# RMS-norm statistics for the feed-forward entry: earlier sum reduction and an early Silu activation on the Scalar engine

A Trainium2 kernel in raw Bass, reviewed for correctness before it was run.

## The reference

~~~python
import jax, jax.numpy as jnp
from jax import lax
import numpy as np
D_MODEL = 2048
BATCH = 1
SEQ = 256
DEPTH = 1
CHUNK = 64
HEAD_DIM = 64
A_Q_HEADS = D_MODEL // 2 // HEAD_DIM
A_KV_HEADS = A_Q_HEADS // 8
A_GROUP = A_Q_HEADS // A_KV_HEADS
A_WINDOW = 128
A_WINDOW_CHUNKS = A_WINDOW // CHUNK
B_HEADS = D_MODEL // 2 // HEAD_DIM
B_LEFT_CHUNKS = 8
B_REL_CLIP = 256
T5_BUCKETS = 32
T5_MAX_DIST = 128
D_FF = -(-8 * D_MODEL // (3 * 256)) * 256
A_QW = A_Q_HEADS * HEAD_DIM
A_KVW = A_KV_HEADS * HEAD_DIM
B_W = B_HEADS * HEAD_DIM
IN_COLS = A_QW + 2 * A_KVW + 3 * B_W + 2 * D_MODEL
EPS = 1e-6
NEG = -1e30
kernel_name = 'hybrid_swa_sink_chunk_relbias_block'
def rms_norm(x, g):
    xf = x.astype(jnp.float32)
    y = xf * lax.rsqrt(jnp.mean(xf * xf, axis=-1, keepdims=True) + EPS)
    return (y * g.astype(jnp.float32)).astype(x.dtype)
def chunk_band(t, n_left):
    nc = t.shape[1]
    pad = [(0, 0)] * t.ndim
    pad[1] = (n_left, 0)
    tp = jnp.pad(t, pad)
    return jnp.concatenate([tp[:, s:s + nc] for s in range(n_left + 1)], axis=2)
def band_valid(n_chunks, n_left):
    c = jnp.arange(n_chunks)[:, None]
    j = jnp.arange((n_left + 1) * CHUNK)[None, :]
    return (c - n_left) * CHUNK + j >= 0
def band_rel(n_left):
    i = np.arange(CHUNK)[:, None]
    j = np.arange((n_left + 1) * CHUNK)[None, :]
    return j - n_left * CHUNK - i
def t5_bucket(rel):
    nb = T5_BUCKETS // 2
    max_exact = nb // 2
    ret = (rel > 0).astype(np.int32) * nb
    n = np.abs(rel)
    large = max_exact + (np.log(np.maximum(n, 1) / max_exact) / np.log(T5_MAX_DIST / max_exact) * (nb - max_exact)).astype(np.int32)
    large = np.minimum(large, nb - 1)
    return (ret + np.where(n < max_exact, n, large)).astype(np.int32)
def mixer_a(q, k, v, q_g, k_g, sink, t5_bias):
    b, s, _ = q.shape
    nc = s // CHUNK
    n_left = A_WINDOW_CHUNKS - 1
    q = rms_norm(q.reshape(b, s, A_Q_HEADS, HEAD_DIM), q_g).reshape(b, nc, CHUNK, A_KV_HEADS, A_GROUP, HEAD_DIM)
    k = rms_norm(k.reshape(b, s, A_KV_HEADS, HEAD_DIM), k_g).reshape(b, nc, CHUNK, A_KV_HEADS, HEAD_DIM)
    v = v.reshape(b, nc, CHUNK, A_KV_HEADS, HEAD_DIM)
    k_band = chunk_band(k, n_left)
    v_band = chunk_band(v, n_left)
    logits = jnp.einsum('bcqhgd,bckhd->bhgcqk', q, k_band).astype(jnp.float32) * HEAD_DIM ** -0.5
    bucket = t5_bucket(band_rel(n_left))
    bias = t5_bias.astype(jnp.float32)[bucket]
    bias = jnp.transpose(bias, (2, 0, 1)).reshape(A_KV_HEADS, A_GROUP, 1, CHUNK, -1)
    valid = band_valid(nc, n_left)[:, None, :]
    logits = jnp.where(valid, logits + bias, NEG)
    sink_logit = jnp.broadcast_to(sink.astype(jnp.float32).reshape(A_KV_HEADS, A_GROUP, 1, 1, 1), logits.shape[:-1] + (1,))
    probs = jax.nn.softmax(jnp.concatenate([logits, sink_logit], axis=-1), axis=-1)[..., :-1]
    o = jnp.einsum('bhgcqk,bckhd->bcqhgd', probs.astype(v_band.dtype), v_band)
    return o.reshape(b, s, A_QW)
def mixer_b(q, k, v, q_g, k_g, rel_bias):
    b, s, _ = q.shape
    nc = s // CHUNK
    n_left = B_LEFT_CHUNKS
    q = rms_norm(q.reshape(b, s, B_HEADS, HEAD_DIM), q_g).reshape(b, nc, CHUNK, B_HEADS, HEAD_DIM)
    k = rms_norm(k.reshape(b, s, B_HEADS, HEAD_DIM), k_g).reshape(b, nc, CHUNK, B_HEADS, HEAD_DIM)
    v = v.reshape(b, nc, CHUNK, B_HEADS, HEAD_DIM)
    k_band = chunk_band(k, n_left)
    v_band = chunk_band(v, n_left)
    logits = jnp.einsum('bcqhd,bckhd->bhcqk', q, k_band).astype(jnp.float32) * HEAD_DIM ** -0.5
    idx = np.clip(band_rel(n_left), -B_REL_CLIP, B_REL_CLIP) + B_REL_CLIP
    bias = rel_bias.astype(jnp.float32)[:, idx][:, None]
    valid = band_valid(nc, n_left)[:, None, :]
    logits = jnp.where(valid, logits + bias, NEG)
    probs = jax.nn.softmax(logits, axis=-1)
    o = jnp.einsum('bhcqk,bckhd->bcqhd', probs.astype(v_band.dtype), v_band)
    return o.reshape(b, s, B_W)
def setup_inputs(seed: int = 0) -> dict:
    key = jax.random.key(seed)
    ks = jax.random.split(key, 17)
    def nrm(k, shape, scale):
        return jax.random.normal(k, shape, jnp.float32) * scale
    return {
        'x': nrm(ks[0], (BATCH, SEQ, D_MODEL), 1.0),
        'norm_mix_g': 1.0 + nrm(ks[1], (DEPTH, D_MODEL), 0.02),
        'w_in': nrm(ks[2], (DEPTH, D_MODEL, IN_COLS), D_MODEL ** -0.5),
        'q_norm_a': 1.0 + nrm(ks[3], (DEPTH, HEAD_DIM), 0.02),
        'k_norm_a': 1.0 + nrm(ks[4], (DEPTH, HEAD_DIM), 0.02),
        'sink_a': nrm(ks[5], (DEPTH, A_Q_HEADS), 1.0),
        't5_bias': nrm(ks[6], (T5_BUCKETS, A_Q_HEADS), 0.3),
        'q_norm_b': 1.0 + nrm(ks[7], (DEPTH, HEAD_DIM), 0.02),
        'k_norm_b': 1.0 + nrm(ks[8], (DEPTH, HEAD_DIM), 0.02),
        'rel_bias_b': nrm(ks[9], (DEPTH, B_HEADS, 2 * B_REL_CLIP + 1), 0.3),
        'w_branch_a': nrm(ks[10], (DEPTH, A_QW, D_MODEL), A_QW ** -0.5),
        'w_branch_b': nrm(ks[11], (DEPTH, B_W, D_MODEL), B_W ** -0.5),
        'w_out': nrm(ks[12], (DEPTH, D_MODEL, D_MODEL), D_MODEL ** -0.5),
        'norm_ffn_g': 1.0 + nrm(ks[13], (DEPTH, D_MODEL), 0.02),
        'w_ffn_gate': nrm(ks[14], (DEPTH, D_MODEL, D_FF), D_MODEL ** -0.5),
        'w_ffn_up': nrm(ks[15], (DEPTH, D_MODEL, D_FF), D_MODEL ** -0.5),
        'w_ffn_down': nrm(ks[16], (DEPTH, D_FF, D_MODEL), D_FF ** -0.5),
    }
def reference(x, norm_mix_g, w_in, q_norm_a, k_norm_a, sink_a, t5_bias, q_norm_b, k_norm_b, rel_bias_b, w_branch_a, w_branch_b, w_out, norm_ffn_g, w_ffn_gate, w_ffn_up, w_ffn_down):
    sizes = (A_QW, A_KVW, A_KVW, B_W, B_W, B_W, D_MODEL, D_MODEL)
    offsets = np.cumsum(sizes)[:-1].tolist()
    h = x
    for l in range(DEPTH):
        xn = rms_norm(h, norm_mix_g[l])
        proj = xn @ w_in[l]
        q_a, k_a, v_a, q_b, k_b, v_b, g_a, g_b = jnp.split(proj, offsets, axis=-1)
        o_a = mixer_a(q_a, k_a, v_a, q_norm_a[l], k_norm_a[l], sink_a[l], t5_bias)
        o_b = mixer_b(q_b, k_b, v_b, q_norm_b[l], k_norm_b[l], rel_bias_b[l])
        merged = jax.nn.sigmoid(g_a) * (o_a @ w_branch_a[l]) + jax.nn.sigmoid(g_b) * (o_b @ w_branch_b[l])
        h = h + merged @ w_out[l]
        hn = rms_norm(h, norm_ffn_g[l])
        h = h + (jax.nn.silu(hn @ w_ffn_gate[l]) * (hn @ w_ffn_up[l])) @ w_ffn_down[l]
    return h
_drawn_inputs = setup_inputs
def setup_inputs(seed=0):
    import zlib
    import numpy as np
    out = dict(_drawn_inputs(seed))
    spreads = {}
    factors = {'norm_mix_g': 8.0,
     'q_norm_a': 8.0,
     'k_norm_a': 8.0,
     'sink_a': 8.0,
     'q_norm_b': 8.0,
     'k_norm_b': 8.0,
     'norm_ffn_g': 3.788}
    for name, (base, spread) in spreads.items():
        noise = np.random.default_rng([zlib.crc32(name.encode()), seed]).standard_normal(out[name].shape)
        drawn = base * np.exp(spread * noise) if base else spread * noise
        out[name] = __import__('jax').numpy.asarray(drawn.astype(out[name].dtype))
    for name, factor in factors.items():
        out[name] = (out[name] * factor).astype(out[name].dtype)
    return out
~~~

## The kernel before

This version passed the check below.

Parts that the change does not touch are left out, as marked.

~~~python
from contextlib import ExitStack
import numpy as np
import concourse.bass as bass
from concourse import mybir
F32 = mybir.dt.float32
F32R = mybir.dt.float32r
ACT = mybir.ActivationFunctionType
ALU = mybir.AluOpType
AX = mybir.AxisListType
P = 128
COLS = 512
GROUP = COLS // P
HD = 64
PIECE_KT = 2
CHUNK_KT = 4
RAW_SLOTS = 4
SPLIT_SLOTS = 4
BIAS_SLOTS = 4
FF_BLOCKS = 4
UNIT_KT = 4
UNIT = UNIT_KT * COLS
HI_SLOTS = 4
LO_SLOTS = 3
QUAD_SLOTS = 6
EPS = 1e-6
NEG = -1e30
REL = 384
SPINS = (6, 6, 12, 4)
ORIGIN = 255
# ... lines 30 to 112 left out
class Panel:
# ... lines 114 to 120 left out
    def add_products(self):
        for name, raw in (("M1", "11"), ("M5", "11"), ("M6", "11"), ("M2", "21"), ("M7", "12"), ("M3", "22"),
                          ("M4", "21")):
            self.add_unit(name, raw, 0)
        rest = self.kts // UNIT_KT - 2
# ... lines 126 to 132 left out
    def a_done(self):
        return self.index("M2", "N0", "N1")
    @property
    def b_done(self):
        return self.index("M4", "N0", "N1")
    @property
    def c_done(self):
# ... lines 140 to 144 left out
FIRST_ORDER = ("O0", "O1", "M1", "O2", "M5", "O3", "M6", "M2", "M7", "N0", "M3", "N1", "M4")
ORDER = ("M1", "N2-", "M5", "N3-", "M6", "M2", "M7", "N0", "M3", "N1", "M4")
SHORT_ORDER = ("M1", "N2-", "M5", "N3-", "M6", "M2", "M7", "M3", "M4", "N0")
# ... lines 148 to 189 left out
def plan_loads(units, first_free):
# ... lines 191 to 200 left out
    def last_use(load):
        p = load.panel
        return {"11": lambda: p.unit["M4"].index - 0.5, "12": lambda: p.unit["M7"].index,
                "22": lambda: p.index("M3", "M7"), "21": lambda: p.unit["M4"].index}.get(
                    load.name, lambda: p.unit[load.name].index)()
    for load in loads:
# ... lines 207 to 215 left out
def build(nc, x, norm_mix_g, w_in, q_norm_a, k_norm_a, sink_a, t5_bias, q_norm_b, k_norm_b, rel_bias_b,
          w_branch_a, w_branch_b, w_out, norm_ffn_g, w_ffn_gate, w_ffn_up, w_ffn_down, onehot, out):
    _, S, D = x.shape
    T = S // P
    KT = D // P
    NB = D // COLS
    QA, QB = w_branch_a.shape[1], w_branch_b.shape[1]
    KVA = (w_in.shape[2] - QA - 3 * QB - 2 * D) // 2
    HA = QA // HD
    KVH = KVA // HD
    PAIRS = QA // P
    NATT = 2 * PAIRS
    NH = COLS // HD
    NG = 2 * KT + 4
    HP = P // 2
    assert T == 2 and KVA == P and QA == QB and HA == t5_bias.shape[1] and S == 4 * HD
    jobs, segments = plan(D, QA, KVA, QB)
    PIECES = jobs[-1].piece0 + jobs[-1].pieces
    last_out, panels = plan_panels(KT, w_ffn_gate.shape[2] // COLS, NB, PIECES)
    units = [u for panel in panels for u in panel.order]
    loads = plan_loads(units, [PIECES - 2 * RAW_SLOTS + 2 * slot + 2 for slot in range(RAW_SLOTS)] + [0, 1])
    SETS = 2 + max(j.set for j in jobs if j.set is not None)
    FIRST_OUT = next(j.piece0 for j in jobs if j.kind == "out")
# ... lines 239 to 242 left out
    with ExitStack() as ctx:
# ... lines 244 to 248 left out
        def at(name, shape, dt, offset):
            return nc.alloc_sbuf_tensor_at(name, shape, dt, offset=offset)
        def sb(name, shape, dt=F32):
            return at(name, shape, dt, take(int(np.prod(shape[1:])) * 4))
        def sem(name):
            return ctx.enter_context(nc.semaphore(name))
        o_raw = take(RAW_SLOTS * CHUNK_KT * COLS * 4)
        raw = at("raw", [P, RAW_SLOTS, CHUNK_KT * COLS], F32, o_raw)
        o_oT_hi = take(KT * S * 4)
        oT_hi = at("oT_hi", [P, KT, S], F32R, o_oT_hi)
        o_w_hi = take(SPLIT_SLOTS * PIECE_KT * COLS * 4)
        w_hi = at("w_hi", [P, SPLIT_SLOTS, PIECE_KT * COLS], F32R, o_w_hi)
        o_oT_lo = take(KT * S * 4)
        oT_lo = at("oT_lo", [P, KT, S], F32R, o_oT_lo)
        o_w_lo = take(SPLIT_SLOTS * PIECE_KT * COLS * 4)
        w_lo = at("w_lo", [P, SPLIT_SLOTS, PIECE_KT * COLS], F32R, o_w_lo)
        quad = [at(f"quad{i}", [P, UNIT], F32, o_raw + i * UNIT * 4) for i in range(QUAD_SLOTS - 1)]
        quad.append(at(f"quad{QUAD_SLOTS - 1}", [P, UNIT], F32, o_oT_lo))
        u_hi = [at(f"u_hi{i}", [P, UNIT], F32R, o_w_hi + (i - 1) * UNIT * 4) for i in range(HI_SLOTS - 1)]
        u_lo = [at(f"u_lo{i}", [P, UNIT], F32R, o_w_lo + (i - 1) * UNIT * 4) for i in range(LO_SLOTS)]
        assert o_raw + (QUAD_SLOTS - 1) * UNIT * 4 <= o_w_hi - UNIT * 4 and o_oT_lo + UNIT * 4 <= o_w_lo - UNIT * 4
        o_xT_hi = take(KT * S * 4)
        o_xT_lo = take(KT * S * 4)
        xT_hi = at("xT_hi", [P, KT, S], F32R, o_xT_hi)
        xT_lo = at("xT_lo", [P, KT, S], F32R, o_xT_lo)
        x21 = at("x21", [P, KT, S], F32, o_xT_hi)[:, 0:GROUP, P:2 * P]
        m5 = at("m5", [P, KT, S], F32, o_xT_hi)[:, 0:GROUP, P:2 * P]
        f21 = at("f21", [P, KT, S], F32, o_xT_lo)[:, 0:GROUP, P:2 * P]
        o_att = take(2 * KT * S * 4)
        qT = at("qT", [P, 3 * PAIRS, S], F32, o_att)
        kT_a = at("kT_a", [P, KVH, S], F32, o_att + 3 * PAIRS * S * 4)
        mT_hi = at("mT_hi", [P, KT, S], F32R, o_att)
        mT_lo = at("mT_lo", [P, KT, S], F32R, o_att + KT * S * 4)
        squares = at("squares", [P, T, D], F32, o_att)
        fT_hi = at("fT_hi", [P, KT, S], F32R, o_att)
        fT_lo = at("fT_lo", [P, KT, S], F32R, o_att + KT * S * 4)
        o_v = take(T * (QB + KVA) * 4)
        v_b = at("v_b", [P, T, QB], F32, o_v)
        v_a = at("v_a", [P, T, KVA], F32, o_v + T * QB * 4)
        t5_hot = at("t5_hot", [t5_bias.shape[0], REL], F32, o_v)
        table_sb = at("table_sb", [HA, REL], F32, o_v + REL * 4)
        g_rows = at("g_rows", [NG - KT, P], F32, o_v + 2 * REL * 4)
        bias = sb("bias", [P, BIAS_SLOTS, 2, 2 * P])
        h = at("h", [P, T, D], F32, o_v)
        fs_hi = at("fs_hi", [P, 4, COLS], F32R, o_v)
        fs_lo = at("fs_lo", [P, 4, COLS], F32R, o_v + 4 * COLS * 4)
        fs = at("fs", [P, 4, COLS], F32, o_v + 4 * COLS * 4)
        o_gate = take(T * D * 4)
        x_rows = at("x_rows", [P, T, D], F32, o_gate)
        gate_a = at("gate_a", [P, T, D], F32, o_gate)
        xs_hi = at("xs_hi", [P, 4, COLS], F32R, o_gate)
        xs_lo = at("xs_lo", [P, 4, COLS], F32R, o_gate + 4 * COLS * 4)
        xs = at("xs", [P, 4, COLS], F32, o_gate + 4 * COLS * 4)
        part = at("part", [P, T, 2 * COLS], F32, o_gate)
        o_stage = take(4 * 2 * 3 * P * 4)
        prob = at("prob", [P, 2, 2, 3 * P], F32, o_stage)
        probT = at("probT", [P, 2, 2, 3 * P], F32, o_stage + 2 * 2 * 3 * P * 4)
        side_a = at("side_a", [P, T, COLS], F32, o_stage)
        side_b = at("side_b", [P, T, COLS], F32, o_stage + T * COLS * 4)
        staged = at("staged", [P, T, COLS], F32, o_stage + 2 * T * COLS * 4)
        evac = at("evac", [P, T, COLS], F32, o_stage)
        u_hi.append(at(f"u_hi{HI_SLOTS - 1}", [P, UNIT], F32R, o_stage + T * COLS * 4))
        ident = sb("ident", [P, P])
        mix_rows = sb("mix_rows", [KT, P])
        g_col = sb("g_col", [P, NG])
        gq = sb("gq", [P, 2])
        sink = sb("sink", [P, HA])
        t5 = sb("t5", [t5_bias.shape[0], HA])
        minus_half = sb("minus_half", [P, T * NH])
        x_ss = sb("x_ss", [P, T])
        x_ms = sb("x_ms", [P, T])
        x_rs = sb("x_rs", [P, T])
        h_ss = sb("h_ss", [P, T, NB])
        h_sum = sb("h_sum", [P, T])
        h_ms = sb("h_ms", [P, T])
        h_rs = sb("h_rs", [P, T])
        q_ss = sb("q_ss", [P, T * NH])
        q_ms = sb("q_ms", [P, T * NH])
        q_rs = sb("q_rs", [P, T * NH])
        top_logit = sb("top_logit", [P, 2, 4])
        minus_top = sb("minus_top", [P, 2, 4])
        row_sum = sb("row_sum", [P, 2, 4])
        sink_gap = sb("sink_gap", [P, 2, 4])
        sink_exp = sb("sink_exp", [P, 2, 4])
        denom = sb("denom", [P, 2, 4])
        inv = sb("inv", [P, 2, 4])
        assert top[0] <= nc.sbuf_usable_end
        table = nc.dram_tensor("bias_table_a", [HA, REL], F32, kind="Internal").ap()
        bank = [ctx.enter_context(nc.psum_tensor(f"bank{i}", [P, COLS], F32)) for i in range(8)]
        S_BANK, T_BANK = 4, 6
        first_landed = [sem(f"first_landed{i}") for i in range(KT // PIECE_KT)]
        landed = [sem(f"landed{i}") for i in range(RAW_SLOTS)]
        hi_ready = sem("hi_ready")
        lo_ready = sem("lo_ready")
        piece_used = sem("piece_used")
        x_landed = [sem(f"x_landed{i}") for i in range(KT // PIECE_KT)]
        mix_landed = sem("mix_landed")
        g_landed = sem("g_landed")
        sink_landed = sem("sink_landed")
        t5_landed = sem("t5_landed")
        table_stored = sem("table_stored")
        bias_landed = [sem(f"bias_landed{i}") for i in range(BIAS_SLOTS)]
        h_landed = sem("h_landed")
        ident_ready = sem("ident_ready")
        masks_ready = sem("masks_ready")
        g_turned = sem("g_turned")
        g_ready = sem("g_ready")
        table_made = sem("table_made")
        table_copied = sem("table_copied")
        pool_step = sem("pool_step")
        dve_step = sem("dve_step")
        x_ss_ready = sem("x_ss_ready")
        x_rs_ready = sem("x_rs_ready")
        h_ss_ready = sem("h_ss_ready")
        h_sum_ready = sem("h_sum_ready")
        h_rs_ready = sem("h_rs_ready")
        x_turned = sem("x_turned")
        x_hi_ready = sem("x_hi_ready")
        scaled_ready = sem("scaled_ready")
        scaled_hi = sem("scaled_hi")
        xT_ready = sem("xT_ready")
        heads_ready = sem("heads_ready")
        q_ss_ready = sem("q_ss_ready")
        q_rs_ready = sem("q_rs_ready")
        heads_normed = sem("heads_normed")
        turned = sem("turned")
        qk_ready = sem("qk_ready")
        v_ready = sem("v_ready")
        scores_ready = sem("scores_ready")
        scores_read = sem("scores_read")
        top_ready = sem("top_ready")
        exp_ready = sem("exp_ready")
        prob_ready = sem("prob_ready")
        prob_turned = sem("prob_turned")
        probT_ready0 = sem("probT_ready0")
        probT_ready1 = sem("probT_ready1")
        o_summed = sem("o_summed")
        o_hi = sem("o_hi")
        o_ready = sem("o_ready")
        ga_ready = sem("ga_ready")
        ga_open = sem("ga_open")
        gb_open = sem("gb_open")
        branch_a_gated = sem("branch_a_gated")
        branch_b_gated = sem("branch_b_gated")
        merged = sem("merged")
        rows_hi = sem("rows_hi")
        mT_ready = sem("mT_ready")
        fT_ready = sem("fT_ready")
        quad_landed = [sem(f"quad_landed{i}") for i in range(QUAD_SLOTS)]
        sum_ready = sem("sum_ready")
        a_summed = sem("a_summed")
# ... lines 400 to 575 left out
        def _(pool):
# ... lines 577 to 606 left out
            def store_h(n):
                cs = columns_of(n)
                pool.wait_ge(h_ready, n + 1)
                pool.dma_start(out_view[:, :, cs], h[:, :, cs]).then_inc(h_stored, 16)
            for n in range(NB - 1):
                store_h(n)
            def sum_q(panel):
# ... lines 614 to 622 left out
            for panel in panels:
                sum_q(panel)
                if panel.n == 0:
                    store_h(NB - 1)
                    pool.wait_ge(h_sum_ready, 1)
                    rsqrt(h_rs[:], h_ms[:], h_sum[:], D, T, h_rs_ready)
                    pool.wait_ge(h_stored, 16 * NB)
                if panel.prev is not None and panel.prev.kind == "down":
                    add_out(panel.prev, 0)
                    add_out(panel.prev, 1)
        @block.scalar
        def _(act):
            A = nc.scalar.activation
# ... lines 636 to 685 left out
            def follow(j, k):
# ... lines 687 to 706 left out
                if j.kind == "gb" and k == 3:
                    act.wait_ge(ga_ready, NB)
                    if not j.first:
                        act.wait_ge(merged, j.n)
# ... lines 711 to 716 left out
                if j.kind == "out" and k == 4:
# ... lines 718 to 720 left out
                    for t in range(T):
                        A(side_b[:, t, :], h[:, t, columns(j)], ACT.Square,
                          accum_out=h_ss[:, t, j.n:j.n + 1]).then_inc(h_ss_ready, 1)
                if j.kind == "out" and k == 6:
                    scaled_to_hi(j.n)
# ... lines 726 to 769 left out
            def unit_hi(u):
                panel, slot = u.panel, u.panel.slot[u.raw]
                if u.name in ("M5", "M6", "M4"):
                    act.wait_ge(sum_ready, sums(panel, {"M5": "P", "M6": "R", "M4": "Z"}[u.name]))
                elif u.name == "M7":
                    act.wait_ge(q_summed, 16 * (panel.n + 1))
# ... lines 776 to 778 left out
                if u.hi == HI_SLOTS - 1:
                    act.wait_ge(xT_ready, KT // PIECE_KT + NB)
                A(u_hi[u.hi][:], quad[slot][:], ACT.Copy).then_inc(hi_ready, 1)
            def gate_opened(panel, t):
                if t == 0:
                    act.wait_ge(a_summed, panel.n + 1)
                    if panel.col == 0:
                        act.wait_ge(h_rs_ready, 1)
                    else:
                        act.wait_ge(turned, SETS + panel.col)
                    if panel.block and panel.block_slot == 0:
                        act.wait_ge(out_added1, 16 * downs_before(panel))
                else:
                    act.wait_ge(piece_used, panel.b_done + 1)
                A(side_a[:, t, :], (a_bank, b_bank)[t](panel)[:], ACT.Silu, scale=h_rs[:, t:t + 1]).then_inc(gate_ready, 1)
            def evacuate(panel, half, t):
                if t == 0:
                    if half:
                        act.wait_ge(out_added0, 16 * (panel.down + 1))
                    elif panel.prev.kind == "down":
                        act.wait_ge(out_added1, 16 * panel.down)
                    else:
                        act.wait_ge(turned, SETS + panel.prev.col + 1)
                if half:
                    act.wait_ge(piece_used, panel.c_done + 1)
                elif t:
                    act.wait_ge(piece_used, panel.b_done + 1)
                else:
                    act.wait_ge(a_summed, panel.n + 1)
                which = ((a_bank, b_bank), (c_bank, e_bank))[half][t]
                A(evac[:, t, :], which(panel)[:], ACT.Copy).then_inc((evacuated0, evacuated1)[half], 1)
            def copy_m5(panel):
                act.wait_ge(piece_used, panel.unit["M5"].index + 1)
                if panel.n:
                    act.wait_ge(e_seeded, panel.n)
                A(m5, by_group(e_bank(panel)[:]), ACT.Copy).then_inc(m5_copied, 1)
            def copy_m1(panel):
                act.wait_ge(piece_used, panel.unit["M1"].index + 1)
                before = panel.prev
                if before is None:
                    act.wait_ge(h_ready, NB - 1)
                elif before.kind == "gu":
                    act.wait_ge(gate_ready, T * (before.col + 1))
                else:
                    act.wait_ge(evacuated0, T * (before.down + 1))
                A(b_bank(panel)[:], a_bank(panel)[:], ACT.Copy).then_inc(m1_copied, 1)
            def hidden_hi(panel):
                act.wait_ge(turned, SETS + panel.col + 1)
                if panel.block_slot == 0:
                    if panel.block:
                        act.wait_ge(fs_ready, panel.block)
                    A(f21, by_group(bank[T_BANK + 1][:]), ACT.Copy).then_inc(f21_ready, 1)
                for t in range(1 if panel.block_slot == 0 else T):
                    A(fT_hi[:, groups(panel.block_slot), tokens(t)], by_group(bank[T_BANK + t][:]),
                      ACT.Copy).then_inc(rows_hi, 1)
            def forms_hi(panel):
                act.wait_ge(fs_summed, panel.block + 1)
                A(fs_hi[:], fs[:], ACT.Copy).then_inc(fs_hi_ready, 1)
            def squares_of(n):
                act.wait_ge(h_ready, n + 1)
                for t in range(T):
                    A(side_b[:, t, :], h[:, t, columns_of(n)], ACT.Square,
                      accum_out=h_ss[:, t, n:n + 1]).then_inc(h_ss_ready, 1)
            def first_unit(u):
                panel = panels[0]
                if u.name == "M6":
                    copy_m1(panel)
                if u.name == "M7":
                    copy_m5(panel)
                unit_hi(u)
                if u.name == "M1":
                    squares_of(NB - 2)
                if u.name == "M6":
                    scaled_to_hi(NB - 2)
                if u.name == "N0":
                    squares_of(NB - 1)
                if u.name == "M3":
                    scaled_to_hi(NB - 1)
            def next_unit(panel, u):
                before = panel.prev
                if u.name == "M6":
                    copy_m1(panel)
                if u.name == "M7":
                    copy_m5(panel)
                unit_hi(u)
                own = u.panel is panel
                if before.kind == "gu":
                    if u.name == "N2" and not own:
                        gate_opened(before, 0)
                    if u.name == "M5":
                        gate_opened(before, 1)
                    if u.name == ("N1" if "N1" in panel.unit else "M4"):
                        hidden_hi(before)
                    if u.name == "M4" and before.block_slot == 1:
                        forms_hi(before)
                else:
                    if u.name == "N2" and not own:
                        evacuate(before, 0, 0)
                    if u.name == "M5":
                        evacuate(before, 0, 1)
                    if u.name == "M4":
                        evacuate(before, 1, 0)
                        evacuate(before, 1, 1)
            for u in panels[0].order:
                first_unit(u)
            for panel in panels[1:]:
                for u in panel.order:
                    next_unit(panel, u)
        @block.vector
        def _(dve):
            V = nc.vector
            steps = [0]
            def in_order(ins):
                steps[0] += 1
                ins.then_inc(dve_step, 1)
                dve.wait_ge(dve_step, steps[0])
            def split_lo(j, k):
                p = j.piece0 + k
                dve.wait_ge(hi_ready, p + 1 + j.off)
                w = PIECE_KT * j.cols
                V.tensor_tensor(w_lo[:, p % SPLIT_SLOTS, 0:w],
                                raw[:, p // 2 % RAW_SLOTS, (p % 2) * w:(p % 2 + 1) * w],
                                w_hi[:, p % SPLIT_SLOTS, 0:w].bitcast(F32), ALU.subtract).then_inc(lo_ready, 1)
            def gained_to_lo(i):
                dve.wait_ge(x_hi_ready, i + 1)
                for c in range(2):
                    kt = 2 * i + c
                    ins = V.scalar_tensor_tensor(xT_lo[:, kt, :], bank[4 + i % 4][:, c * S:(c + 1) * S],
                                                 g_col[:, kt:kt + 1], xT_hi[:, kt, :].bitcast(F32),
                                                 ALU.mult, ALU.subtract)
                ins.then_inc(xT_ready, 1)
            def scale_h(n, sets):
                dve.wait_ge(turned, sets)
                if n:
                    dve.wait_ge(xT_ready, KT // PIECE_KT + n)
                g0 = KT + n * GROUP
                for t in range(T):
                    ins = V.tensor_tensor(by_group(staged[:, t, :]), by_group(bank[T_BANK + t][:]),
                                          g_col[:, g0:g0 + GROUP, None].to_broadcast([P, GROUP, P]), ALU.mult)
                ins.then_inc(scaled_ready, 1)
            def scaled_to_lo(n):
                dve.wait_ge(scaled_hi, n + 1)
                turn = "p k (t s) -> p t k s"
                ts = 1 if n == 0 else T
                V.tensor_tensor(xT_lo[:, groups(n), :].rearrange(turn, t=T)[:, 0:ts],
                                staged[:].rearrange("p t (k s) -> p t k s", k=GROUP)[:, 0:ts],
                                xT_hi[:, groups(n), :].bitcast(F32).rearrange(turn, t=T)[:, 0:ts],
                                ALU.subtract).then_inc(xT_ready, 1)
            def turned_to_lo(dst_hi, dst_lo, at_group, sets_before, ready):
                for t in range(T):
                    dve.wait_ge(rows_hi, T * sets_before + t + 1)
                    V.tensor_tensor(dst_lo[:, groups(at_group), tokens(t)],
                                    bank[T_BANK + t][:].rearrange("p (k s) -> p k s", k=GROUP),
                                    dst_hi[:, groups(at_group), tokens(t)].bitcast(F32),
# ... lines 933 to 1094 left out
            def sum_z(panel):
                dst = quad[panel.slot["21"]][:]
                V.tensor_tensor(dst, dst, quad[panel.slot["11"]][:], ALU.add).then_inc(sum_ready, 1)
            def seed_c(panel):
                dve.wait_ge(piece_used, panel.unit["M6"].index + 1)
                two_back = panel.prev.prev if panel.prev is not None else None
                if panel.n == 1:
                    dve.wait_ge(h_ready, NB)
                if two_back is not None and two_back.kind == "down":
                    dve.wait_ge(evacuated1, T * (two_back.down + 1))
                dve.wait_ge(m5_copied, panel.n + 1)
                V.tensor_tensor(by_group(c_bank(panel)[:]), m5, by_group(b_bank(panel)[:]),
                                ALU.subtract).then_inc(c_seeded, 1)
            def seed_e(panel):
                dve.wait_ge(piece_used, panel.unit["M7"].index + 1)
                V.tensor_tensor(by_group(e_bank(panel)[:]), m5, by_group(b_bank(panel)[:]),
                                ALU.subtract).then_inc(e_seeded, 1)
            def hidden(panel, t):
                if t:
                    dve.wait_ge(piece_used, panel.c_done + 1)
                else:
                    dve.wait_ge(c_summed, panel.n + 1)
                dve.wait_ge(gate_ready, T * panel.col + t + 1)
                V.scalar_tensor_tensor(side_a[:, t, :], (c_bank, e_bank)[t](panel)[:], h_rs[:, t:t + 1],
                                       side_a[:, t, :], ALU.mult, ALU.mult).then_inc(hidden_ready, 1)
            def hidden_lo(panel):
                top = [bank[T_BANK + t][:] for t in range(T)]
                first = panel.block_slot == 0
                dve.wait_ge(rows_hi, T * NB + hidden_turned(panel) + (1 if first else T))
                if first:
                    if panel.block == 0:
                        dve.wait_ge(h_stored, 16 * NB)
                    dve.wait_ge(f21_ready, panel.block + 1)
                    in_order(V.tensor_tensor(by_group(fs[:, 2, :]), by_group(top[0]), f21, ALU.subtract))
                if panel.block_slot == 1:
                    V.tensor_tensor(by_group(fs[:, 0, :]), f21, by_group(top[1]), ALU.subtract)
                    in_order(V.scalar_tensor_tensor(fs[:, 1, :], fs[:, 2, :], -1.0, top[1], ALU.mult, ALU.subtract))
                    V.tensor_tensor(fs[:, 3, :], fs[:, 1, :], top[0], ALU.add).then_inc(fs_summed, 1)
                for t in range(1 if first else T):
                    V.tensor_tensor(fT_lo[:, groups(panel.block_slot), tokens(t)], by_group(top[t]),
                                    fT_hi[:, groups(panel.block_slot), tokens(t)].bitcast(F32),
                                    ALU.subtract).then_inc(fT_ready, 1)
            def forms_lo(panel):
                dve.wait_ge(fs_hi_ready, panel.block + 1)
                V.tensor_tensor(fs_lo[:], fs[:], fs_hi[:].bitcast(F32), ALU.subtract).then_inc(fs_ready, 1)
            def add_last_to_h():
                dve.wait_ge(piece_used, last_out.unit[f"O{KT // UNIT_KT - 1}"].index + 1)
                for t in range(T):
                    cs = columns_of(NB - 1)
                    ins = V.tensor_tensor(h[:, t, cs], bank[2 + t][:], h[:, t, cs], ALU.add)
                ins.then_inc(h_ready, 1)
            def first_unit(u):
                panel = panels[0]
                unit_lo(u)
                if u.name == "O1":
                    dve.wait_ge(piece_used, PIECES)
                    add_to_h(jobs[-1], h_ready)
                if u.name == "M1":
                    sum_p(panel)
                if u.name == "M5":
                    sum_r(panel)
                if u.name == "O3":
                    scale_h(NB - 2, SETS - 1)
                if u.name == "M6":
                    scaled_to_lo(NB - 2)
                if u.name == "M2":
                    add_last_to_h()
                if u.name == "M7":
                    seed_c(panel)
                if u.name == "N0":
                    scale_h(NB - 1, SETS)
                if u.name == "M3":
                    seed_e(panel)
                    scaled_to_lo(NB - 1)
                    sum_z(panel)
                if u.name == "M4":
                    dve.wait_ge(h_ss_ready, T * NB)
                    V.tensor_reduce(h_sum[:], h_ss[:], AX.X, ALU.add).then_inc(h_sum_ready, 1)
            def next_unit(panel, u):
                before = panel.prev
                gu = before.kind == "gu"
                own = u.panel is panel
                unit_lo(u)
                if u.name == "M1":
                    sum_p(panel)
                if u.name == "N3" and not own or u.name == "M5" and "N3" not in before.unit:
                    sum_r(panel)
                if u.name == "M2":
                    sum_z(panel)
                    if gu:
                        hidden(before, 0)
                if u.name == "M7":
                    if gu:
                        hidden(before, 1)
                    seed_c(panel)
                if u.name == ("M4" if panel.prev.kind == "gu" and "N1" not in panel.unit else "M3"):
                    seed_e(panel)
                if gu and (u.name == ("N1" if "N1" in panel.unit else "M4")):
                    hidden_lo(before)
                if u.name == "M4" and gu and before.block_slot == 1:
                    forms_lo(before)
            for u in panels[0].order:
                first_unit(u)
            for panel in panels[1:]:
                for u in panel.order:
                    next_unit(panel, u)
            def add_part(half, t, col0=0, cols=COLS):
                sums = ((a_bank, b_bank), (c_bank, e_bank))[half][t](panels[-1])
                if cols < COLS and col0 == 0:
                    sums = bank[T_BANK]
                dst = part[:, t, half * COLS + col0:half * COLS + col0 + cols]
                V.tensor_tensor(dst, sums[:, col0:col0 + cols], dst, ALU.add).then_inc(tail_ready, 1)
            left = part[:, 1, COLS:COLS + COLS // 2]
            dve.wait_ge(part_landed, 16)
            dve.wait_ge(e_seeded, panels[-1].n + 1)
            V.tensor_tensor(left, e_bank(panels[-1])[:, 0:COLS // 2], left, ALU.add).then_inc(e_left_added, 1)
            dve.wait_ge(piece_used, max(panels[-1].a_done, panels[-1].b_done) + 1)
            add_part(0, 0)
            add_part(0, 1)
            dve.wait_ge(c_summed, panels[-1].n + 1)
            add_part(1, 0)
            dve.wait_ge(e_left_summed, 1)
            dve.wait_ge(e_left_added, 1)
            add_part(1, 1, 0, COLS // 2)
            dve.wait_ge(piece_used, panels[-1].c_done + 1)
            add_part(1, 1, COLS // 2, COLS // 2)
        @block.tensor
        def _(pe):
            M = nc.tensor.matmul
            turn = nc.tensor.transpose
            def turn_x(i):
                pe.wait_ge(x_landed[i], 16)
                if i >= 4:
                    pe.wait_ge(xT_ready, i - 3)
                for c in range(2):
                    for t in range(T):
                        col = (2 * i + c) * P
                        ins = turn(bank[4 + i % 4][:, c * S + t * P:c * S + (t + 1) * P], x_rows[:, t, col:col + P],
                                   ident[:])
                ins.then_inc(x_turned, 1)
            def spin(n):
                for _ in range(n):
                    turn(bank[7][:, 0:P], ident[:], ident[:])
            def turn_set(j):
                pe.wait_ge(*staged_for(j))
                src = h[:, :, columns(j)] if j.kind == "out" else staged
                for t in range(T):
                    for g in range(KVH if j.kind == "kv" else GROUP):
                        ins = turn(bank[T_BANK + t][:, g * P:(g + 1) * P], src[:, t, g * P:(g + 1) * P], ident[:])
                ins.then_inc(turned, 1)
            def scores(i):
# ... lines 1246 to 1363 left out
            def turn_hidden(panel):
# ... lines 1365 to 1368 left out
                else:
                    pe.wait_ge(scaled_ready, NB)
                for t in range(T):
                    for g in range(GROUP):
# ... lines 1373 to 1382 left out
            def out_unit(u):
                pe.wait_ge(lo_ready, u.index + 1)
                if u.kt0 == 0:
                    pe.wait_ge(h_ready, NB - 2)
                for t in range(T):
                    ins = product(u, bank[2 + t], *rows_of((mT_hi, mT_lo), u.kt0, t), u.kt0 == 0)
                ins.then_inc(piece_used, 1)
            def unit(u):
# ... lines 1391 to 1393 left out
                if u.name == "M1":
                    if before is None:
                        pe.wait_ge(h_ready, NB - 1)
                    elif before.kind == "gu":
                        pe.wait_ge(gate_ready, T * before.col + 1)
# ... lines 1399 to 1402 left out
                if u.name == "M5":
                    two_back = before.prev if before is not None else None
                    if panel.n == 1:
                        pe.wait_ge(h_ready, NB)
                    if two_back is not None and two_back.kind == "gu":
                        pe.wait_ge(hidden_ready, T * (two_back.col + 1))
# ... lines 1409 to 1424 left out
                if u.name == "M3":
                    pe.wait_ge(c_seeded, panel.n + 1)
                    ins = product(u, c_bank(panel), *combined(panel, 3), False)
                if u.name == "M4":
                    pe.wait_ge(e_seeded, panel.n + 1)
                    ins = product(u, b_bank(panel), *own(panel, UNIT_KT, 1), False)
                if u.name in ("N0", "N1", "N2", "N3"):
                    left_ready(panel, u.kt0 // GROUP)
                    top, bottom = (a_bank, b_bank) if u.name in ("N0", "N1") else (c_bank, e_bank)
                    ins = product(u, top(panel), *own(panel, u.kt0, 0), False)
                    if u.index == panel.a_done:
# ... lines 1436 to 1447 left out
            for u in panels[0].order:
# ... lines 1449 to 1452 left out
                if u.name == "M1":
                    turn_h(NB - 2)
                if u.name == "M2":
                    turn_h(NB - 1)
            for panel in panels[1:]:
                for u in panel.order:
# ... lines 1459 to 1461 left out
_INS = ["x", "norm_mix_g", "w_in", "q_norm_a", "k_norm_a", "sink_a", "t5_bias", "q_norm_b", "k_norm_b", "rel_bias_b",
# ... lines 1463 to 1471 left out
def kernel(**inputs):
# ... lines 1473 to 1476 left out
    for name in _INS + ["onehot"]:
        a = t5_one_hot() if name == "onehot" else np.ascontiguousarray(inputs[name])
        arrays[f"in_{name}"] = a
        args.append(nc.dram_tensor(f"in_{name}", a.shape, mybir.dt.from_np(a.dtype), kind="ExternalInput").ap())
    out = nc.dram_tensor("out", inputs["x"].shape, F32, kind="ExternalOutput").ap()
# ... lines 1482 to 1485 left out
~~~

## The change

The change shortens the path from the last output columns to the first feed-forward gate. The Scalar engine runs a tiny Silu on the finished sums of squares into a new scratch buffer `h_warm`, so the Silu table is already active when `gate_opened` needs it. The Vector engine reduces `h_ss` to `h_sum` after unit N1 instead of M4, so the Pool engine can compute `h_rs` earlier.

~~~diff
--- before.py
+++ after.py
@@ -320,8 +320,9 @@
         x_rs = sb("x_rs", [P, T])
         h_ss = sb("h_ss", [P, T, NB])
         h_sum = sb("h_sum", [P, T])
         h_ms = sb("h_ms", [P, T])
+        h_warm = sb("h_warm", [P, NB])
         h_rs = sb("h_rs", [P, T])
         q_ss = sb("q_ss", [P, T * NH])
         q_ms = sb("q_ms", [P, T * NH])
         q_rs = sb("q_rs", [P, T * NH])
@@ -853,8 +854,9 @@
                 if u.name == "N0":
                     squares_of(NB - 1)
                 if u.name == "M3":
                     scaled_to_hi(NB - 1)
+                    A(h_warm[:], h_ss[:, 0, :], ACT.Silu)
             def next_unit(panel, u):
                 before = panel.prev
                 if u.name == "M6":
                     copy_m1(panel)
@@ -1166,9 +1168,9 @@
                 if u.name == "M3":
                     seed_e(panel)
                     scaled_to_lo(NB - 1)
                     sum_z(panel)
-                if u.name == "M4":
+                if u.name == "N1":
                     dve.wait_ge(h_ss_ready, T * NB)
                     V.tensor_reduce(h_sum[:], h_ss[:], AX.X, ALU.add).then_inc(h_sum_ready, 1)
             def next_unit(panel, u):
                 before = panel.prev
~~~

## The check

The check is the build for the chip, then a run in the instruction-level simulator with its race detector on. The run must end, and the outputs must be finite and agree with the reference within bounds. The ways it can end:

A. it passes
B. a data race: two accesses to the same memory (SBUF, PSUM or DRAM) that nothing orders, a PSUM bank conflict among them
C. a semaphore race: a wait that different increments can meet, or an increment or clear that is not ordered with a wait and can change what the wait sees
D. deadlock or hang: instructions wait on each other for ever, whether the build finds the cycle, the simulator stops, or the run times out
E. NaN or inf turns up in an output or on the way
F. wrong values: finite, but they differ from the reference by more than the check allows
G. a read of memory that was never written or still holds another tile's data, or an access out of bounds
H. the build refuses the kernel: no space, an operand or instruction that the hardware rules do not allow, or a check of the builder such as low-precision accumulation
I. the chip stops the program with an error

## The review, before the run

**Read of `h_ss` by the new Silu (least trust).** `A(h_warm[:], h_ss[:, 0, :], ACT.Silu)` reads four columns per partition. All of them are written on the Scalar engine by `accum_out=h_ss[:, t, n:n + 1]`. The last column, n = NB-1 = 3, comes from `squares_of(NB - 1)` at unit N0, and the Silu runs at M3, the very next unit in `FIRST_ORDER`.

The Scalar stream there is: `unit_hi(N0)`, Square t=0 (writes `h_ss[:, 0, 3]`), Square t=1, `unit_hi(M3)`, `scaled_to_hi(NB - 1)`, Silu. Program order on one engine does not make a written value visible to a later read. The Trainium skill's VectorE page says a same-engine read-after-write needs a semaphore, and reports a stale ScalarE accumulator output used as the next op's scale. The squares do increment `h_ss_ready`, but the Scalar engine does not wait on it between these squares and the Silu.

**Is there an indirect path?** A wait before the Silu would have to depend on one of three increments: `h_ss_ready` 7 or 8, `hi_ready` of M3, or `scaled_hi` NB.
- `scaled_to_hi(NB - 1)` depends on the Vector engine's `scale_h(NB - 1, SETS)`. That runs after `unit_lo(N0)`, and the `hi_ready` it needs was posted before the squares. Its own waits are `turned` of this last set and `xT_ready` of an earlier one.
- `unit_hi(M3)` can depend only on a landed quad and on earlier units that freed its slot. Those predate the squares.
- `xT_ready` 12 follows `scaled_hi` NB, so it is later than any wait M3 could satisfy.

No path closes. Columns 0 to 2 are ordered through many units of `hi_ready`, `lo_ready` and `piece_used`; column 3 is not.

**Does the author's style treat this as a hazard?** Yes. The Vector engine has `in_order` with `dve_step`, and Pool has `pool_step`. The tail executes `dve.wait_ge(e_left_added, 1)` before re-reading `left`, although three `add_part` calls lie between. The intervening Scalar instructions could hide the effect on silicon, but they are no declared order for a race detector.

**Moved reduction.** N1 occurs once in `FIRST_ORDER`, before M4. `dve.wait_ge(h_ss_ready, T * NB)` needs 8: two per column block, the last two at Scalar N0. `unit_lo(N1)` already needs the Scalar engine to be past that point, so there is no cycle. Pool still gets one `h_sum_ready`, so the counts are unchanged. Safe.

**Concurrent reads of `h_ss`.** The Silu and the reduction both only read, and nothing writes `h_ss` afterwards. Safe.

**`h_warm`.** It has its own address, one writer and no reader. No WAR or WAW hazard.

**Space.** The allocations sum to about 211,800 bytes per partition against 208 KiB = 212,992. Sixteen more bytes fit, provided the base and rounding in the omitted `take` are small. The later small buffers stay 4-byte aligned.

**Shapes and numerics.** Input and output are both [128, 4] float32. Sums of squares are finite and non-negative, so Silu is finite, and its result is unused. The output values do not depend on the new instruction.

**PSUM.** No bank access is added or moved.

Chances: A 0.16, B 0.77, C 0.01, D 0.02, E 0.01, F 0.01, G 0.01, H 0.01, I 0.00.

Forecast: B

## The result

The version failed with a data race.

~~~text
RaceCondition: Single-core race (core 0)
READ(h_ss_111) without proper synchronization with prior op WRITE(h_ss_111) which is Activation instruction #413, but this READ is only synchronized with Activation instructions through #412.
Prior Instruction I-1736 : ACT Activation wait:S[h_ready]>=4 out=[dt.float32@side_b_97_set:[[1024, 128], [1, 512]], dt.float32@h_ss_111_set+3:[[8, 128], [1, 1]]] in=[dt.float32@h_84_set+1536:[[4096, 128], [1, 512]], 0, 1, 0] func=ActivationFunctionType.Square  update:S[h_ss_ready]++1
Current Instruction I-1743 : ACT Activation out=[dt.float32@h_warm_114_set:[[4, 128], [1, 4]]] in=[dt.float32@h_ss_111_set:[[8, 128], [1, 4]], 0, 1, 0] func=ActivationFunctionType.Silu 
~~~

## The repair

A later version passed the same check. Against the failing version:

~~~diff
--- before.py
+++ after.py
@@ -849,19 +849,19 @@
                 unit_hi(u)
                 if u.name == "M1":
                     squares_of(NB - 2)
                 if u.name == "M6":
                     scaled_to_hi(NB - 2)
                 if u.name == "N0":
                     squares_of(NB - 1)
                 if u.name == "M3":
                     scaled_to_hi(NB - 1)
-                    A(h_warm[:], h_ss[:, 0, :], ACT.Silu)
+                    A(h_warm[:], ident[:, 0:NB], ACT.Silu)
             def next_unit(panel, u):
                 before = panel.prev
                 if u.name == "M6":
                     copy_m1(panel)
                 if u.name == "M7":
                     copy_m5(panel)
                 unit_hi(u)
                 own = u.panel is panel
                 if before.kind == "gu":
~~~

## Why

The fault is the input of the new line `A(h_warm[:], h_ss[:, 0, :], ACT.Silu)`. It reads elements 0 to 3 of `h_ss`, which hold the t = 0 sums of squares for the four column blocks. Element 3 is written by the Scalar engine itself, through `accum_out=h_ss[:, t, n:n + 1]` in `squares_of(NB - 1)`.

The tool's message can be counted out. The prior instruction is a Square that waits for `h_ready` to reach 4, reads `h` at element offset 1536 and writes `h_ss` at offset 3. In `squares_of`, the wait is `act.wait_ge(h_ready, n + 1)`, so n is 3. Offset 1536 is 3 × 512, which is column block 3 at t = 0, and `h_ss` offset 3 is t = 0, n = 3. The current instruction is the Silu, over `h_ss` elements 0 to 3.

`FIRST_ORDER` ends "N0", "M3", "N1", "M4". The Scalar engine's `first_unit` therefore emits, in this order:

- the copy of `unit_hi` for N0;
- the Square for t = 0, and then the Square for t = 1;
- the copy of `unit_hi` for M3;
- the work of `scaled_to_hi(NB - 1)`;
- the Silu.

Each Square increments `h_ss_ready`, but the only wait on that semaphore in the lines shown is on the Vector engine: `dve.wait_ge(h_ss_ready, T * NB)`. Nothing orders the Silu after the completion of the Square. The checker does not accept program order on one engine as that order.

The message says the read is synchronized with Activation instructions only through #412, and the Square is #413. By the order above, #412 would be the N0 copy. It is probably ordered through `hi_ready`, the Vector engine's `scale_h(NB - 1, SETS)`, `scaled_ready` and `scaled_to_hi`. The bodies of `unit_lo` and `scaled_to_hi` are left out, so this chain is an inference. Elements 0 to 2 were written by earlier Scalar instructions and fall inside the ordered range. Row t = 1 is not read at all.

The repair changes one line to `A(h_warm[:], ident[:, 0:NB], ACT.Silu)`. The Silu no longer touches `h_ss`, so the racing pair does not exist. This is a cure and not a way of quieting the checker. `h_warm` has no reader, so its value never mattered and a finite input of that shape whose writes, earlier and later, are ordered with the read would serve. `ident` is such an input. The lines that write it are left out, but the repaired version passed with this read in place.

Two parts of the change had nothing to do with the fault and stay as they were in the version that passed. One is the allocation of `h_warm`. The other is the reduction moved from M4 to N1, whose read of `h_ss` is ordered by its wait for 8.

A wait in front of the Silu, `act.wait_ge(h_ss_ready, T * (NB - 1) + 1)`, should also order the read, because the Square for t = 0 of the last block posts the seventh increment (not run). It would keep a data dependence that the instruction does not need.

The runs do not show whether the early Silu saves time.

## On a chip

The output would very likely be unharmed: by the code, `h_warm` is never read, so a stale element 3 would be discarded. The hazard class itself is real, since the Trainium skill's page "VectorE: DVE Perf Modes" reports a ScalarE accumulator output read stale, as the next op's `scale` operand, without a semaphore. Here other Scalar instructions lie between the write and the read, and nothing shown measures that spacing on ScalarE.

## The review in hindsight

The review was right. The deciding step was to list the Scalar stream from N0 to M3 and ask which wait could prove the Squares of the last column block complete; it concluded "column 3 is not" ordered, and the tool named exactly that write.

One flaw is that some links were stated as fact although the lines are left out. "`unit_hi(M3)` can depend only on a landed quad and on earlier units that freed its slot" covers waits that are not printed, and so does the account of what `scaled_to_hi(NB - 1)` waits for. The conclusion held, and the tool's "#412" agrees with it, but those steps were expectations.

The review also did not draw the simplest consequence of its own remark that the Silu's result is unused: the input could be any settled buffer. That is what the repair did.

## What to carry to other kernels

When an instruction is added only for a side effect, such as making an activation table active, its operands are still real accesses: give it an input whose writer is already ordered long before, and check that any later write to that input is ordered after the read. An accumulator output counts as a write like any other, and program order on the same engine did not order a later read of it for the race detector. For each new read, find the last write to every element and name the wait or explicit drain that proves that write complete; a semaphore which only another engine waits on does not help the reader unless the reader in turn waits, directly or through further engines, for something which that engine posts after its own wait.
